# Reciprocal-sum kernel: new load and chunk schedule, PE-made row sums and operand copies, delayed row reductions, and per-engine program order

A Trainium2 kernel in Tile, reviewed for correctness before it was run.

## The reference

~~~python
import numpy as np
def setup_inputs():
    batch, seq, dim = 32, 512, 1024
    return {
        "x": np.abs(np.random.randn(batch, seq, dim)).astype(np.float32) + 1e-6,
    }
def reference(x: np.ndarray) -> np.ndarray:
    return np.sum(1.0 / x, axis=-1).astype(np.float32)
import numpy as _np_drawn
_drawn = setup_inputs
def setup_inputs():
    _np_drawn.random.seed(35531676)
    return _drawn()
~~~

## The kernel before

This version passed the check below.

~~~python
from contextlib import ExitStack
import concourse.bass as bass
import concourse.tile as tile
from concourse import bass_utils, mybir
from concourse._compat import with_exitstack
from concourse.hw_specs import get_activation_tables
from concourse.masks import make_identity
@with_exitstack
def kernel_body(
    ctx: ExitStack,
    tc: tile.TileContext,
    x: bass.AP,
    out: bass.AP,
):
    nc = tc.nc
    f32 = mybir.dt.float32
    P = 128
    D = 1024
    H = D // 2
    F = 128
    S = float(2**17)
    GP, DV = nc.gpsimd, nc.vector
    A, B, C = (2, 0, GP, False), (2, 0, GP, True), (1, 1, GP, False)
    GROUPS = (
        [A, B, A, B, C, B, A, B] * 7
        + [A, B, A, B, A]
        + [(1, 0, GP, True), (1, 0, GP, False)] * 2
        + [(1, 0, GP, True), (1, 0, DV, True)]
    )
    Ln = mybir.ActivationFunctionType.Ln
    Exp = mybir.ActivationFunctionType.Exp
    mult = mybir.AluOpType.mult
    add = mybir.AluOpType.add
    x_v = x.flatten_outer_dims().rearrange("(p f) d -> p f d", p=P)
    out_v = out.flatten().rearrange("(p f) -> p f", p=P)
    act_sets = list(get_activation_tables(nc.m.arch).keys())
    nc.scalar.add_instruction(
        mybir.InstLoadActFuncSet(
            name=nc.get_next_instruction_name(),
            act_func_set_id=act_sets.index("natural_log_exp_and_others"),
            ins=[],
            outs=[],
        )
    )
    xpool = ctx.enter_context(tc.tile_pool(name="xpool", bufs=16))
    ppool = ctx.enter_context(tc.tile_pool(name="ppool", bufs=4))
    opool = ctx.enter_context(tc.tile_pool(name="opool", bufs=1))
    rpool = ctx.enter_context(
        tc.tile_pool(name="rpool", bufs=2, space=bass.MemoryType.PSUM)
    )
    spool = ctx.enter_context(
        tc.tile_pool(name="spool", bufs=2, space=bass.MemoryType.PSUM)
    )
    sums = opool.tile([P, F], f32)
    ident = opool.tile([P, P], f32)
    make_identity(nc, ident)
    c0 = 0
    for np_, ns, eng, on_pe in GROUPS:
        n = np_ + ns
        xt = xpool.tile([P, n, D], f32, tag="xt")
        nc.sync.dma_start(out=xt, in_=x_v[:, c0 : c0 + n, :])
        pr = ppool.tile([P, np_, H], f32, tag="pr")
        eng.tensor_tensor(out=pr, in0=xt[:, :np_, :H], in1=xt[:, :np_, H:], op=mult)
        if on_pe:
            sm = spool.tile([P, np_, H], f32, tag="sm")
            for j in range(np_):
                for h in range(2):
                    nc.tensor.matmul(
                        sm[:, j, :],
                        lhsT=ident,
                        rhs=xt[:, j, h * H : (h + 1) * H],
                        start=h == 0,
                        stop=h == 1,
                    )
        for j in range(np_, n):
            nc.scalar.activation(out=xt[:, j, :], in_=xt[:, j, :], func=Ln)
            nc.scalar.activation(
                out=xt[:, j, :],
                in_=xt[:, j, :],
                func=Exp,
                scale=-1.0,
                accum_out=sums[:, c0 + j : c0 + j + 1],
            )
        nc.scalar.activation(out=pr, in_=pr, func=Ln, scale=S)
        if on_pe:
            rc = pr
        else:
            rc = rpool.tile([P, np_, H], f32, tag="rc")
        nc.scalar.activation(out=rc, in_=pr, func=Exp, scale=-1.0)
        for j in range(np_):
            if on_pe:
                row, rec = rc[:, j, :], sm[:, j, :]
            else:
                row = xt[:, j, :].rearrange("p (h e) -> p h e", h=2)
                rec = rc[:, j, :].unsqueeze(1).to_broadcast([P, 2, H])
            nc.vector.tensor_tensor_reduce(
                out=row,
                in0=row,
                in1=rec,
                scale=S,
                scalar=0.0,
                op0=mult,
                op1=add,
                accum_out=sums[:, c0 + j : c0 + j + 1],
            )
        c0 += n
    assert c0 == F, c0
    nc.sync.dma_start(out=out_v, in_=sums)
_INS = ['x']
_OUTS = [((32, 512), 'float32')]
def kernel(**inputs):
    import numpy as _np
    import concourse.bacc as _bacc
    import concourse.tile as _tile
    from concourse import mybir as _mybir
    from concourse.bass_utils import run_bass_kernel_spmd as _run
    nc = _bacc.Bacc("TRN2", target_bir_lowering=False, num_devices=1)
    arrays, args = {}, []
    for name in _INS:
        a = _np.ascontiguousarray(inputs[name])
        if a.dtype.kind in "iu":
            a = a.astype(_np.int64)
        arrays[f"in_{name}_dram"] = a
        args.append(nc.dram_tensor(f"in_{name}_dram", a.shape, _mybir.dt.from_np(a.dtype), kind="ExternalInput").ap())
    for i, (shape, dtype) in enumerate(_OUTS):
        dt = _mybir.dt.from_np(_np.dtype(dtype))
        args.append(nc.dram_tensor(f"out_{i}_dram", shape, dt, kind="ExternalOutput").ap())
    with _tile.TileContext(nc) as tc:
        kernel_body(tc, *args)
    r = _run(nc, [arrays], core_ids=[0])
    got = tuple(r.results[0][f"out_{i}_dram"] for i in range(len(_OUTS)))
    return got[0]
~~~

## The change

The kernel sums 1/x along rows by pairing the halves of a row, since 1/a + 1/b = (a+b)/(ab), with Ln and Exp on ScalarE giving 1/(ab). The change loads eight, four or two columns per DMA and splits each load into two-column chunks. GpSimd makes most products; in some chunks the PE forms a+b in PSUM, and in some it also copies one half to PSUM so that VectorE can make a product. Each chunk's reductions are issued one chunk late, and nearly every instruction is held in program order so that the engines overlap as planned.

~~~diff
--- before.py
+++ after.py
@@ -18,20 +18,14 @@
     D = 1024
     H = D // 2
     F = 128
     S = float(2**17)
-    GP, DV = nc.gpsimd, nc.vector
-    A, B, C = (2, 0, GP, False), (2, 0, GP, True), (1, 1, GP, False)
-    GROUPS = (
-        [A, B, A, B, C, B, A, B] * 7
-        + [A, B, A, B, A]
-        + [(1, 0, GP, True), (1, 0, GP, False)] * 2
-        + [(1, 0, GP, True), (1, 0, DV, True)]
-    )
+    A, B, C = (2, 0, 0), (2, 2, 0), (2, 2, 1)
+    LOADS = [[A, B, A, C]] * 8 + [[A, B], [A, C]] * 6 + [[A], [B], [A], [C]] * 2
     Ln = mybir.ActivationFunctionType.Ln
     Exp = mybir.ActivationFunctionType.Exp
     mult = mybir.AluOpType.mult
-    add = mybir.AluOpType.add
+    plus = mybir.AluOpType.add
     x_v = x.flatten_outer_dims().rearrange("(p f) d -> p f d", p=P)
     out_v = out.flatten().rearrange("(p f) -> p f", p=P)
     act_sets = list(get_activation_tables(nc.m.arch).keys())
     nc.scalar.add_instruction(
@@ -41,71 +35,106 @@
             ins=[],
             outs=[],
         )
     )
-    xpool = ctx.enter_context(tc.tile_pool(name="xpool", bufs=16))
-    ppool = ctx.enter_context(tc.tile_pool(name="ppool", bufs=4))
+    xpool = ctx.enter_context(tc.tile_pool(name="xpool", bufs=4))
+    epool = ctx.enter_context(tc.tile_pool(name="epool", bufs=4))
+    ppool = ctx.enter_context(tc.tile_pool(name="ppool", bufs=6))
     opool = ctx.enter_context(tc.tile_pool(name="opool", bufs=1))
+    spool = ctx.enter_context(
+        tc.tile_pool(name="spool", bufs=3, space=bass.MemoryType.PSUM)
+    )
+    bpool = ctx.enter_context(
+        tc.tile_pool(name="bpool", bufs=1, space=bass.MemoryType.PSUM)
+    )
     rpool = ctx.enter_context(
         tc.tile_pool(name="rpool", bufs=2, space=bass.MemoryType.PSUM)
-    )
-    spool = ctx.enter_context(
-        tc.tile_pool(name="spool", bufs=2, space=bass.MemoryType.PSUM)
     )
     sums = opool.tile([P, F], f32)
     ident = opool.tile([P, P], f32)
     make_identity(nc, ident)
+    keep = tc.keep_in_program_order
+    def add(bank, *halves):
+        for k, half in enumerate(halves):
+            i = nc.tensor.matmul(
+                bank,
+                lhsT=ident,
+                rhs=half,
+                start=k == 0,
+                stop=k == len(halves) - 1,
+            )
+            keep(i)
+    def sum_row(c, row, fac):
+        i = nc.vector.tensor_tensor_reduce(
+            out=row,
+            in0=row,
+            in1=fac,
+            scale=S,
+            scalar=0.0,
+            op0=mult,
+            op1=plus,
+            accum_out=sums[:, c : c + 1],
+        )
+        keep(i)
+    def sum_rows(c, xc, pr, sm, rc):
+        m, e = xc.shape[1], len(sm)
+        for j in range(e, m):
+            row = xc[:, j, :].rearrange("p (h e) -> p h e", h=2)
+            sum_row(c + j, row, rc[:, j - e, :].unsqueeze(1).to_broadcast([P, 2, H]))
+        for j in range(e):
+            sum_row(c + j, pr[:, j, :], sm[j])
+    waiting = None
     c0 = 0
-    for np_, ns, eng, on_pe in GROUPS:
-        n = np_ + ns
-        xt = xpool.tile([P, n, D], f32, tag="xt")
-        nc.sync.dma_start(out=xt, in_=x_v[:, c0 : c0 + n, :])
-        pr = ppool.tile([P, np_, H], f32, tag="pr")
-        eng.tensor_tensor(out=pr, in0=xt[:, :np_, :H], in1=xt[:, :np_, H:], op=mult)
-        if on_pe:
-            sm = spool.tile([P, np_, H], f32, tag="sm")
-            for j in range(np_):
-                for h in range(2):
-                    nc.tensor.matmul(
-                        sm[:, j, :],
-                        lhsT=ident,
-                        rhs=xt[:, j, h * H : (h + 1) * H],
-                        start=h == 0,
-                        stop=h == 1,
-                    )
-        for j in range(np_, n):
-            nc.scalar.activation(out=xt[:, j, :], in_=xt[:, j, :], func=Ln)
-            nc.scalar.activation(
-                out=xt[:, j, :],
-                in_=xt[:, j, :],
-                func=Exp,
-                scale=-1.0,
-                accum_out=sums[:, c0 + j : c0 + j + 1],
-            )
-        nc.scalar.activation(out=pr, in_=pr, func=Ln, scale=S)
-        if on_pe:
-            rc = pr
+    for chunks in LOADS:
+        n = sum(m for m, _, _ in chunks)
+        if n > 2:
+            xt = xpool.tile([P, n, D], f32, tag="xt")
         else:
-            rc = rpool.tile([P, np_, H], f32, tag="rc")
-        nc.scalar.activation(out=rc, in_=pr, func=Exp, scale=-1.0)
-        for j in range(np_):
-            if on_pe:
-                row, rec = rc[:, j, :], sm[:, j, :]
-            else:
-                row = xt[:, j, :].rearrange("p (h e) -> p h e", h=2)
-                rec = rc[:, j, :].unsqueeze(1).to_broadcast([P, 2, H])
-            nc.vector.tensor_tensor_reduce(
-                out=row,
-                in0=row,
-                in1=rec,
-                scale=S,
-                scalar=0.0,
-                op0=mult,
-                op1=add,
-                accum_out=sums[:, c0 + j : c0 + j + 1],
-            )
+            xt = epool.tile([P, n, D], f32, tag="xe")
+        keep(nc.sync.dma_start(out=xt, in_=x_v[:, c0 : c0 + n, :]))
+        made, q = [], 0
+        for m, e, v in chunks:
+            pr = ppool.tile([P, m, H], f32, tag="pr")
+            for j in range(v):
+                b = bpool.tile([P, H], f32, tag="b")
+                add(b, xt[:, q + j, H:])
+                i = nc.vector.tensor_tensor(
+                    out=pr[:, j, :], in0=xt[:, q + j, :H], in1=b, op=mult
+                )
+                keep(i)
+            made.append(pr)
+            q += m
+        q = 0
+        for (m, e, v), pr in zip(chunks, made):
+            xc = xt[:, q : q + m, :]
+            if v < m:
+                i = nc.gpsimd.tensor_tensor(
+                    out=pr[:, v:, :], in0=xc[:, v:, :H], in1=xc[:, v:, H:], op=mult
+                )
+                keep(i)
+            sm = []
+            for j in range(e):
+                s = spool.tile([P, H], f32, tag="s")
+                add(s, xc[:, j, :H], xc[:, j, H:])
+                sm.append(s)
+            if waiting:
+                sum_rows(*waiting)
+            keep(nc.scalar.activation(out=pr, in_=pr, func=Ln, scale=S))
+            rc = None
+            if e < m:
+                rc = rpool.tile([P, m - e, H], f32, tag="rc")
+                i = nc.scalar.activation(
+                    out=rc, in_=pr[:, e:, :], func=Exp, scale=-1.0
+                )
+                keep(i)
+            if e:
+                r = pr[:, :e, :]
+                keep(nc.scalar.activation(out=r, in_=r, func=Exp, scale=-1.0))
+            waiting = c0 + q, xc, pr, sm, rc
+            q += m
         c0 += n
     assert c0 == F, c0
+    sum_rows(*waiting)
     nc.sync.dma_start(out=out_v, in_=sums)
 _INS = ['x']
 _OUTS = [((32, 512), 'float32')]
 def kernel(**inputs):
~~~

## The check

The check is the build for the chip, then a run in the instruction-level simulator with its race detector on. The run must end, and the outputs must be finite and agree with the reference within bounds. The ways it can end:

A. it passes
B. a data race: two accesses to the same memory (SBUF, PSUM or DRAM) that nothing orders, a PSUM bank conflict among them
C. a semaphore race: a wait that different increments can meet, or an increment or clear that is not ordered with a wait and can change what the wait sees
D. deadlock or hang: instructions wait on each other for ever, whether the build finds the cycle, the simulator stops, or the run times out
E. NaN or inf turns up in an output or on the way
F. wrong values: finite, but they differ from the reference by more than the check allows
G. a read of memory that was never written or still holds another tile's data, or an access out of bounds
H. the build refuses the kernel: no space, an operand or instruction that the hardware rules do not allow, or a check of the builder such as low-precision accumulation
I. the chip stops the program with an error

## The review, before the run

**Column coverage.** `LOADS` holds 8 loads of 8 columns, 12 of 4 and 8 of 2. That is 64 + 48 + 16 = 128, which satisfies `assert c0 == F`. `waiting = c0 + q, xc, pr, sm, rc` is evaluated before `c0 += n`, so a reduction moved into the next load keeps its own columns. The closing `sum_rows(*waiting)` drains the last chunk before the output DMA. All 128 columns of `sums` are written.

**SBUF space.** `xt` takes 4 × 32 KiB, `xe` 4 × 8 KiB, `pr` 6 × 4 KiB, and `sums` plus `ident` 1 KiB. The total is 185 KiB, below the roughly 208 KiB that the Trainium skill's SBUF page gives as usable.

**PSUM space.** `s` takes 3 banks and `b` takes 1. `rc` is `[P, 2, H]`, two banks, with two slots, so 4. The total is exactly 8 banks. `rc` exists only for A chunks (`if e < m`), always with two rows. No two tiles share a bank, so a `start=True` matmul cannot disturb another group.

**Slots under fixed order (most delicate).** Because `keep` pins the engine streams, a slot needed before its release could lock up. Live tiles in program order are as follows.
- `s`: B and C each take two and always alternate with A. `sum_rows(*waiting)` in the A between them frees the earlier pair. At most 2 are live against 3 slots.
- `b`: one per load that contains a C, read at once by the `tensor_tensor` that follows. 1 of 1.
- `rc`: written after the previous chunk's reductions and read in the next chunk; two A chunks are never adjacent. 1 of 2.
- `pr`: C's tile is first written at the load head, ahead of A and B. At the next head, the old C, the new C and the new A are live, so 3 of 6. Unwritten tiles in `made` hold no slot.
- `xt`/`xe`: the current load plus the delayed one, so at most 2 of 4.

First writes of a tag follow code order, so the earliest unissued instruction can always obtain its slot.

**Cross-engine cycle.** VectorE's early product for the next C precedes the reductions of the last chunk of the previous load. It needs only the new load, `b` and a free `pr` slot. The PE reaches `b` after the previous C's sums, and those wait on B's reductions, which are earlier on VectorE. No cycle results.

**Ordering of data.** Tile derives the waits.
- For A, the in-place write to `xc` follows the GpSimd read through Ln and Exp.
- For B and C, the reduction reads `pr` after the Exp and `sm[j]` after its stop matmul.
- A later DMA into an `xt` slot waits on every reader of the old tile.
- `sums` gets disjoint columns.

**Uninitialised reads.** For C, VectorE writes `pr[:, 0, :]` and GpSimd writes `pr[:, 1:, :]` before Ln reads the whole tile. For A and B, GpSimd writes all of it. Every load fills its whole tile.

**Operand rules.** GpSimd touches only SBUF. Each VectorE instruction has one SBUF and one PSUM tensor input, within the PSUM page's limit of one PSUM input. Each matmul output is 512 fp32, one bank. The broadcast reduce form is unchanged. Renaming the ALU constant to `plus` avoids a clash with the new helper `add`.

**Numerics.** The identity matmul in fp32 was already used for a+b; copying one half is the same operation with one term. S = 2^17 is applied in Ln and undone in the reduce. With x at least 1e-6 and products up to a few tens, Ln and Exp stay in the range the old paired rows used. Zero off-diagonals meet finite data only.

**Least trust.** `tc.keep_in_program_order` is new here, and its definition is not visible. It would have to be missing, or impose more than same-engine order, to break the build. Strict order across engines would still admit the program order traced above.

A 86%, B 3%, C 1%, D 4%, E 1%, F 2%, G 1%, H 2%, I 0%.

Forecast: A.

## The result

The version passed the check. It also gave the right result on a Trainium2 chip.

## Why

**PSUM space is exactly full.** `s` is one bank in three slots, `b` one bank in one slot, and `rc` is `[P, m - e, H]` with m − e = 2, so two banks in two slots. That makes 3 + 1 + 4 = 8, the number of banks the Trainium skill's PSUM page gives. `bufs=4` on `spool` would need nine, which the pools could not place (not run).

No two of these tiles share a bank. A matmul issued with `start=k == 0` therefore cannot clear the bits of another open sum.

**Slots across the delayed reductions.** Each chunk's `sum_rows(*waiting)` is issued in the following chunk, so a finished chunk keeps its tiles for one chunk longer. The `pr` tile of a C chunk lives longest. VectorE first writes it at the load head, and it is reduced in the next load's first chunk, or after the loop for the last C. In code order at most three `pr` tiles are live: for example the old C, the new C and the new A. There are six slots.

With one `pr` slot the kernel would lock in its first load. C's early product would take the slot, and the first A's product on GpSimd would wait for it. C gives the slot up after its own GpSimd product, Ln and reductions, which come later than A's on their engines (not run).

For `s`, B and C take two tiles each and an A chunk always lies between them. The A after B reduces B before C's `add` calls are reached. Two are live against three slots.

**The single `b` slot.** PE writes `b`, and the next VectorE instruction in code order, `in1=b`, reads it and ends its life. The next `b` matmul can wait for that read, because the read precedes everything the new `b` feeds.

**Operand sources.** The early product takes `xt[:, q + j, :H]` from SBUF and `b` from PSUM. The PSUM page states that a second PSUM tensor input of a VectorE instruction is read as zeros. Had both halves been sent through PE, on the chip the product would have been zero and Ln would have received zero (not run). GpSimd still reads both its halves from SBUF, as it must, since it cannot reach PSUM.

**Data carried between chunks.** `waiting = c0 + q, xc, pr, sm, rc` stores the column base as a computed number and refers to that chunk's own tiles and views. Rebinding `xt`, `pr` and `rc` later does not change it, and `sm = []` makes a new list each chunk. Storing only `q` and adding `c0` at reduction time would shift columns whenever a load boundary lies between (not run). The loads cover 64 + 48 + 16 = 128 columns, and the last chunk is reduced after the loop.

**Complete writes before reads.** For C, VectorE fills row 0 of `pr` and `pr[:, v:, :]` on GpSimd fills row 1 before Ln reads the tile. For A and B, v = 0 and GpSimd fills both rows.

**Numerics.** The formula, S and the Ln/Exp chain for paired rows are as before. The new arithmetic is a one-term identity matmul that copies a half. The pass shows that this copy is accurate enough for the bounds; it does not give its error.

**What stays open.** The definition of `tc.keep_in_program_order` is not shown. The pass proves that it exists and accepts these instructions, not whether it orders within one engine or across engines. The slot counts above hold for either reading. No run with a part left out is shown, so no single margin is tested by itself.

## On a chip

A simulator pass alone would leave open how closely the chip's Ln and Exp match the model. It would also leave open whether chip timing meets an interleaving the simulator did not run. The reported correct result on Trainium2 answers the first, within the bounds used, for the data of that run; that other timings are safe rests on the code's dependencies.

## The review in hindsight

The forecast of A was right. The deciding step was the slot and bank count under fixed order: "The total is exactly 8 banks" and "the old C, the new C and the new A are live, so 3 of 6". It placed the early VectorE product before the old C's reductions in code order, which is one place where a lock could arise, and showed that the product needs nothing those reductions release.

Its 8 KiB for each `xe` slot is also right, since `if n > 2` sends the four-column loads to the `xt` pool.

One sentence is looser than the code. In "those wait on B's reductions", with three `s` slots only one of C's two sums has to wait for a slot that B used; the other can take the third. The conclusion does not change. Naming `tc.keep_in_program_order` as least trusted was fair, because its definition was not visible.

## What to carry to other kernels

When reductions are delayed by a chunk and engine streams are pinned to program order, list the live tiles of each tag at every first write, in code order, and compare with `bufs`. Look hardest at a tile written early by the same engine that later releases its predecessor. Add up PSUM in whole banks over all pools, and confirm that each VectorE instruction takes at most one tensor from PSUM and that GpSimd takes none. Check that whatever is carried to the next trip is captured by value, the column base included.
